# A change to a kernel

A Trainium2 kernel in Tile. Each change is traced through the code before it is run; then its result is given, and at the end why.

## The inputs

From the reference program:

~~~python
D_MODEL = 1024
BATCH = 1
SEQ = 2048
DEPTH = 1
MLA_HEADS = 4
MLA_NOPE = 128
MLA_ROPE = 64
MLA_V = 128
Q_LORA = D_MODEL // 4
KV_LORA = D_MODEL // 8
MLA_QK = MLA_NOPE + MLA_ROPE
MLA_WIDTH = MLA_HEADS * MLA_V
DIFF_HEADS = 4
DIFF_D = 64
DIFF_V = 2 * DIFF_D
DIFF_QK_WIDTH = DIFF_HEADS * 2 * DIFF_D
DIFF_WIDTH = DIFF_HEADS * DIFF_V
MIX_WIDTH = MLA_WIDTH + DIFF_WIDTH
IN_WIDTH = Q_LORA + KV_LORA + MLA_ROPE + 2 * DIFF_QK_WIDTH + DIFF_WIDTH
SPLITS = (Q_LORA, Q_LORA + KV_LORA, Q_LORA + KV_LORA + MLA_ROPE,
          Q_LORA + KV_LORA + MLA_ROPE + DIFF_QK_WIDTH,
          Q_LORA + KV_LORA + MLA_ROPE + 2 * DIFF_QK_WIDTH)
D_FF = 4 * D_MODEL
N_BUCKETS = 32
MAX_DISTANCE = 128
ROPE_THETA = 10000.0
EPS = 1e-6
Q_BLOCK = 128
kernel_name = "hybrid_mla_diffattn_encoder_layer"
_drawn_inputs = setup_inputs
def setup_inputs(seed: int = 0) -> dict:
    key = jax.random.key(seed)
    ks = jax.random.split(key, 24)
    f32 = jnp.float32
    def w(k, shape, fan_in):
        return jax.random.normal(k, shape, f32) * fan_in ** -0.5
    def gain(k, shape):
        return 1.0 + 0.02 * jax.random.normal(k, shape, f32)
    L = DEPTH
    return {
        "x": jax.random.normal(ks[0], (BATCH, SEQ, D_MODEL), f32),
        "attn_norm_w": gain(ks[1], (L, D_MODEL)),
        "w_in": w(ks[2], (L, D_MODEL, IN_WIDTH), D_MODEL),
        "q_a_norm_w": gain(ks[3], (L, Q_LORA)),
        "w_uq": w(ks[4], (L, Q_LORA, MLA_HEADS * MLA_QK), Q_LORA),
        "kv_a_norm_w": gain(ks[5], (L, KV_LORA)),
        "w_ukv": w(ks[6], (L, KV_LORA, MLA_HEADS * (MLA_NOPE + MLA_V)), KV_LORA),
        "mla_q_norm_w": gain(ks[7], (L, MLA_QK)),
        "mla_k_norm_w": gain(ks[8], (L, MLA_QK)),
        "diff_q_norm_w": gain(ks[9], (L, DIFF_D)),
        "diff_k_norm_w": gain(ks[10], (L, DIFF_D)),
        "lambda_q1": 0.1 * jax.random.normal(ks[11], (L, DIFF_D), f32),
        "lambda_k1": 0.1 * jax.random.normal(ks[12], (L, DIFF_D), f32),
        "lambda_q2": 0.1 * jax.random.normal(ks[13], (L, DIFF_D), f32),
        "lambda_k2": 0.1 * jax.random.normal(ks[14], (L, DIFF_D), f32),
        "diff_out_norm_w": gain(ks[15], (L, DIFF_V)),
        "w_out": w(ks[16], (L, MIX_WIDTH, D_MODEL), MIX_WIDTH),
        "mlp_norm_w": gain(ks[17], (L, D_MODEL)),
        "w_up": w(ks[18], (L, D_MODEL, D_FF), D_MODEL),
        "w_down": w(ks[19], (L, D_FF, D_MODEL), D_FF),
        "rel_bias": 0.5 * jax.random.normal(ks[20], (N_BUCKETS, DIFF_HEADS), f32),
    }
def setup_inputs(seed=0):
    import zlib
    import numpy as np
    out = dict(_drawn_inputs(seed))
    spreads = {}
    factors = {'q_a_norm_w': 8.0,
     'kv_a_norm_w': 8.0,
     'mla_q_norm_w': 8.0,
     'mla_k_norm_w': 8.0,
     'diff_q_norm_w': 4.787,
     'diff_k_norm_w': 4.698,
     'lambda_k2': 2.838,
     'diff_out_norm_w': 27.606,
     'mlp_norm_w': 9.249}
    for name, (base, spread) in spreads.items():
        noise = np.random.default_rng([zlib.crc32(name.encode()), seed]).standard_normal(out[name].shape)
        drawn = base * np.exp(spread * noise) if base else spread * noise
        out[name] = __import__('jax').numpy.asarray(drawn.astype(out[name].dtype))
    for name, factor in factors.items():
        out[name] = (out[name] * factor).astype(out[name].dtype)
    return out
~~~

## The kernel

This version passes the check below. Parts that the changes do not touch are left out, as marked.

~~~python
import math
import re
from contextlib import ExitStack
import numpy as np
import concourse.bass as bass
import concourse.tile as tile
from concourse import mybir
from concourse._compat import with_exitstack
F32 = mybir.dt.float32
F32R = mybir.dt.float32r
F16 = mybir.dt.float16
BF16 = mybir.dt.bfloat16
AF = mybir.ActivationFunctionType
ALU = mybir.AluOpType
AX = mybir.AxisListType.X
P = 128
S = 2048
D = 1024
NT = S // P
KD = D // P
CQ, CKV, RP = 256, 128, 64
GA = CQ + CKV + RP
IN_W = GA + 3 * 512
H = 4
FF = 4096
NFF = FF // P
EPS = 1e-6
LAM_INIT = 0.8 - 0.6 * math.exp(0.0)
SB, OB = 7, 1
QS = 2.0 ** 11
PS_ = 2.0 ** 12
VS = 2.0 ** 13
NPAIR = NFF // 2
GP = 2
PAIRS = {1: (0, 0), 2: (1, 1), 3: (6, 2), 4: (2, 6), 5: (3, 3), 6: (4, 4), 7: (5, 5)}
TOK = re.compile(r"([a-zA-Z]+?)(\d+)(['\"]?)(\d*)")
def _f(ap):
    return ap.bitcast(F32)
@with_exitstack
def encoder_layer(ctx: ExitStack, tc: tile.TileContext, a, out, stop=None):
    nc = tc.nc
    pool = ctx.enter_context(tc.tile_pool(name="sb", bufs=1))
    work = ctx.enter_context(tc.tile_pool(name="wk", bufs=1))
    psum = ctx.enter_context(tc.tile_pool(name="ps", bufs=1, space=bass.MemoryType.PSUM))
    drp = ctx.enter_context(tc.tile_pool(name="dr", bufs=1, space=bass.MemoryType.DRAM))
    const_pad = 48
    uid = [0]
    def nm(s):
        uid[0] += 1
        return f"{s}_{uid[0]}"
    BUFS = {"L": 7, "W": 22, "P": 8, "X4": 3, "N2": 6}
    def sb(tag, shape, dt=F32):
        return work.tile(shape, dt, tag=tag, name=nm(tag), bufs=BUFS[tag])
    def const(name, shape, dt=F32):
        return pool.tile(shape, dt, tag=name, name=name, bufs=1)
    def small(tag, shape, bufs=2, dt=F32):
        return pool.tile(shape, dt, tag=tag, name=nm(tag), bufs=bufs)
    turn = [0]
    def ps():
        turn[0] += 1
        return pso() if turn[0] % 8 == 0 else ps1()
    def ps1():
        return psum.tile([P, 512], F32, tag="D", name=nm("D"), bufs=SB)
    def pso():
        return psum.tile([P, 512], F32, tag="O", name=nm("O"), bufs=OB)
    def dram(name, shape, dt=F32):
        return drp.tile(shape, dt, tag=name, name=name)
    NOSYNC = mybir.DependencyInfo(mybir.DependencyClass.NoSync, mybir.DependencyReason.DATA)
    last = {}
    def ordered(ins):
        e = ins.ins.engine
        if e in last:
            tc.add_manual_dep(ins.ins, last[e].name, NOSYNC, reason="order")
        last[e] = ins.ins
    fence = {}
    def behind(*ins):
        for i in ins:
            f = fence.get(i.ins.engine)
            if f is not None:
                tc.add_manual_dep(i.ins, f.name, NOSYNC, reason="order")
    def set_fence(*ins):
        for i in ins:
            fence[i.ins.engine] = i.ins
    chain = [True]
    def dma(o, i):
        ins = nc.sync.dma_start(o, i)
        if chain[0]:
            ordered(ins)
    act = nc.scalar.activation
    mm = nc.tensor.matmul
    V = nc.vector
    G = nc.gpsimd
    def split(h, l, src, scale=None):
        hv = _f(h) if h.dtype == F32R else h
        if scale is None:
            return act(h, src, AF.Copy), V.tensor_tensor(l, src, hv, ALU.subtract)
        return act(h, src, AF.Copy, scale=scale), V.scalar_tensor_tensor(l, src, scale, hv, ALU.mult, ALU.subtract)
    def mm3(o, ah, al, bh, bl, first, last, more=False):
        return [
            mm(o, ah, bh, start=first, stop=False, skip_group_check=more),
            mm(o, ah, bl, start=False, stop=False, skip_group_check=more),
            mm(o, al, bh, start=False, stop=last, skip_group_check=more),
        ]
    def gscale(o, i, sc):
        return G.tensor_scalar(o, i, sc, 0.0, ALU.mult, ALU.add)
    root = []
    def rsqrt(o, d, tag, n):
        t = small(tag + "t", [P, n])
        u = small(tag + "u", [P, n])
        V.reciprocal(t, d)
        root.append(act(o, t, AF.Sqrt))
        V.tensor_tensor(u, o, o, ALU.mult)
        V.tensor_tensor(u, u, d, ALU.mult)
        V.tensor_scalar(u, u, -0.5, 1.5, ALU.mult, ALU.add)
        V.tensor_tensor(o, o, u, ALU.mult)
        return t
# ... lines 117 to 120 left out
    W_AT, W_QA, W_KV, W_ML, W_DO = 0, 8, 10, 11, 19
    def vec_setup():
        dma(wvec[:, W_QA : W_QA + 2], a["q_a_norm_w"].rearrange("o (k p) -> p (o k)", p=P))
        dma(wvec[:, W_KV : W_KV + 1], a["kv_a_norm_w"].rearrange("o (k p) -> p (o k)", p=P))
        dma(wvec[:, W_ML : W_ML + 8], a["mlp_norm_w"].rearrange("o (k p) -> p (o k)", p=P))
        dma(wvec[:, W_DO : W_DO + 1], a["diff_out_norm_w"].rearrange("o (k p) -> p (o k)", p=P))
# ... lines 127 to 135 left out
    NORMS = (("mla_q_norm_w", "mla_k_norm_w"), ("diff_q_norm_w", "diff_k_norm_w"))
    wr = []
    def attn_loads():
        wr.append(sb("N2", [P, 2, 256]))
        for j, (q, k) in enumerate(NORMS):
            n = (192, 64)[j]
            o = (0, 192)[j]
            dma(wr[0][:, 0, o : o + n], a[q].rearrange("o d -> (o d)").partition_broadcast(P))
            dma(wr[0][:, 1, o : o + n], a[k].rearrange("o d -> (o d)").partition_broadcast(P))
        dma(rb_b, a["rel_bias"].rearrange("b h -> (b h)").partition_broadcast(P))
# ... lines 146 to 189 left out
    hcD = [dram(f"hcD{i}", [P, 7, 2, 512], F16) for i in range(4)]
# ... lines 191 to 249 left out
    def load_wA():
        for q in range(4):
            raw = sb("P", [P, 2, GA])
            dma(raw, w_in[:, 2 * q : 2 * q + 2, 0:GA])
            wh = sb("W", [P, 2, GA], F32R)
            wl = sb("W", [P, 2, GA], F32R)
            for k in range(2):
                wA.append((wh[:, k, :], wl[:, k, :], raw[:, k, :]))
    def split_w(ws, w0):
        for k, (wh, wl, raw) in enumerate(ws):
            split(wh, wl, raw, wvec[:, w0 + k : w0 + k + 1])
    wU = []
    def load_wu():
        for src, n in ((a["w_uq"][0, 0:P, :], 768), (a["w_uq"][0, P : 2 * P, :], 768), (a["w_ukv"][0], D)):
            raw = sb("P", [P, n])
            dma(raw, src)
            wU.append((sb("W", [P, n], F32R), sb("W", [P, n], F32R), raw))
    wB, rawB = {}, {}
    def load_wB(g, q):
        raw = rawB[g, q] = sb("P" if 4 * g + q < 10 else "X4", [P, 2, 512])
        c0 = GA + 512 * g
        dma(raw, w_in[:, 2 * q : 2 * q + 2, c0 : c0 + 512])
# ... lines 272 to 274 left out
            w = sb("L", [P, 2, 2, 512], F32R)
# ... lines 276 to 295 left out
    def load_x(t):
        xt = sb("X4", [P, D])
        ins = nc.sync.dma_start(xt, x_ap[t])
        if chain[0]:
            ordered(ins)
        else:
            set_fence(ins)
        return xt
    def make_xT(xt):
        xh = sb("W", [P, KD, P], F32R)
        xl = sb("W", [P, KD, P], F32R)
        for hf in range(2):
            pt = ps()
            for k in range(4):
                c = 4 * hf + k
                nc.tensor.transpose(pt[:, k * P : (k + 1) * P], xt[:, c * P : (c + 1) * P], ident)
            v = pt.rearrange("p (k c) -> p k c", k=4)
            s = split(xh[:, 4 * hf : 4 * hf + 4, :], xl[:, 4 * hf : 4 * hf + 4, :], v)
            set_fence(*s)
        return xh, xl
    def junk(n):
        return sb("N2", [P, n], BF16)
# ... lines 318 to 320 left out
        act(junk(D), xt, AF.Square, accum_out=st[:, 0:1])
# ... lines 322 to 336 left out
        cT = sb("X4", [P, 2, 3, P], F32R)
# ... lines 338 to 357 left out
        zq = sb("W", [P, H, 192])
# ... lines 359 to 368 left out
        kr2 = sb("W", [P, 2, 512])
# ... lines 370 to 386 left out
        rs = small("rsA", [P, 12])
# ... lines 388 to 393 left out
        tq = tm[:, 0:H, :]
# ... lines 395 to 413 left out
    def weigh(v, c0, c1):
        w = wrow[:, c0:c1].unsqueeze(1).to_broadcast([P, v.shape[1], c1 - c0])
        G.tensor_tensor(v, v, w, ALU.mult)
    def flat(v):
        return v.rearrange("p a b c -> p (a b c)")
    def sweepA_keys(t, zq, kp, rot):
        tok = slice(t * P, (t + 1) * P)
        st = sb("N2", [P, H, 2, P], F16)
        split(st[:, :, 0], st[:, :, 1], kp, QS)
        dma(flat(kA[tok]), flat(st))
        st = sb("N2", [P, H, 2, RP], F16)
        split(st[:, :, 0], st[:, :, 1], rot, QS)
        dma(kR[tok].rearrange("t h c -> t (h c)"), flat(st))
    def sweepA_queries(t, zq, kp, rot):
        tok = slice(t * P, (t + 1) * P)
        weigh(zq, 0, 192)
        st = sb("N2", [P, H, 2, P], F16)
        split(st[:, :, 0], st[:, :, 1], zq[:, :, 0:P])
        dma(qA[tok, :, 0:2, :].rearrange("t h i c -> t h (i c)"), st.rearrange("p h i c -> p h (i c)"))
        st = sb("N2", [P, H, 2, 2, RP], F16)
        split(st[:, :, 0], st[:, :, 1], zq[:, :, P:192].unsqueeze(2).to_broadcast([P, H, 2, RP]))
        dma(qA[tok, :, 2:4, :].rearrange("t h i c -> t h (i c)"), st.rearrange("p h i g c -> p h (i g c)"))
# ... lines 436 to 456 left out
        rs = small("rsB", [P, 8])
# ... lines 458 to 477 left out
    TAIL = S - 3 * P
# ... lines 479 to 481 left out
    def keys(d, h):
        if d == 0:
            parts = [(("n", 0), kA[:, h, 0]), (("n", 1), kA[:, h, 1]), ("r", kR[:, h])]
        else:
            parts = [(("ab"[j % 2], j // 2), kB[:, h, j]) for j in range(4)]
        for n, src in parts:
            t = kv[d, h][n] = sb("W", [P, S], F16)
            yield t, src
    def turn_in(o, src):
        return nc.sync.dma_start_transpose(o, src)
    def load_band(h):
        b = kv[1, h]["band"] = sb("N2", [P, 384])
        dma(b, bandD[h][127 : 127 + 128 * 511].rearrange("(p j) -> p j", j=511)[:, 0:384])
    def load_cols(tiles, c0, c1):
        for t, src in tiles:
            turn_in(t[:, c0:c1].unsqueeze(1), src[c0:c1])
    def raw_v(d, h, q, tag):
        src = vD[d][:, h * P : (h + 1) * P].rearrange("(k p) d -> p k d", p=P)
        raw = sb(tag, [P, 8, P])
        behind(nc.sync.dma_start(raw, src[:, 8 * q : 8 * q + 8, :]))
        return raw
    def split_v(d, h, sl, raw):
        v = sb("W", [P, 8, 2, P], F16)
        split(v[:, :, 0, :], v[:, :, 1, :], raw, vsc[:, 4 * d + h : 4 * d + h + 1])
        sl.setdefault("v", []).append(v)
    def load_q(d, h, g):
        c = slice(512 * g, 512 * g + 512)
        q = sb("X4", [P, 4, 512], F16)
        behind(turn_in(q, (qA, qB)[d][c, h].rearrange("t j c -> t (j c)")))
        return q
    def tile_of(t):
        return (t - 1) % NT
# ... lines 514 to 524 left out
    def split_group(g):
        for q in range(4 if (g, 0) not in wB else 0):
            split_wB(g, q)
    def lower(t):
        if t < NT:
            fr[t] = sweepA_front(xs.pop(t), xT[t])
# ... lines 531 to 606 left out
        def __init__(self, passes, sg, lns, qt, band, sm):
            self.passes, self.sg, self.lns, self.qt, self.band, self.sm = passes, sg, lns, qt, band, sm
            self.nmx = small("nmx", [P, 8], 4)
            self.n = 0
            self.ch = []
            self.p = []
        def scores(self, c):
            s = ps1()
            kc = slice(512 * c, 512 * c + 512)
            for j, (st, mv) in enumerate(self.passes):
                ordered(mm(s, st, mv[:, kc], start=j == 0, stop=j == len(self.passes) - 1))
            self.ch.append(s)
# ... lines 619 to 632 left out
        def shift(self):
            self.nm = small("nm1", [P, 1], 4)
            ordered(V.tensor_reduce(self.nm, self.nmx[:, 0 : self.n], AX, ALU.max, negate=True))
            ordered(V.tensor_scalar(self.nm, self.nm, self.sg, self.lns, ALU.mult, ALU.add))
        def exp(self, c):
            if c % 2 == 0:
                self.p.append(sb("P", [P, 1024]))
            o = self.p[-1][:, 512 * (c % 2) : 512 * (c % 2) + 512]
            last_exp[:] = [act(o, self.ch[c], AF.Exp, bias=self.nm, scale=self.sg, accum_out=self.sm[:, c : c + 1])]
            ordered(last_exp[0])
    class Step:
        def __init__(self, h, qt, q, sl):
# ... lines 645 to 664 left out
            self.hl, self.pT, self.o = [None] * 2, [None] * 2, [None] * 2
        def sums(self, d):
            s1, r = self.s1[d], self.r[d]
            ordered(V.tensor_reduce(s1, self.sm[d], AX, ALU.add))
            ordered(V.reciprocal(r, s1))
            if d:
                self.cc = small("cc", [P, 1], 3)
                ordered(V.scalar_tensor_tensor(self.cc, s1[:, 0:1], neglam, r[:, 1:2], ALU.mult, ALU.mult))
        def rows(self, d):
            r = self.r[d]
            ordered(G.tensor_tensor(r[:, 0:1], r[:, 0:1], vin[:, H * d + self.h : H * d + self.h + 1], ALU.mult))
        def diff(self, hf):
            p1, p2 = self.soft[1].p[hf], self.soft[2].p[hf]
            ordered(V.scalar_tensor_tensor(p1, p2, self.cc, p1, ALU.mult, ALU.add))
        def hi(self, d, hf):
            if hf == 0:
                self.hl[d] = sb("L", [P, 2, S], F16)
            o = self.hl[d][:, 0, 1024 * hf : 1024 * hf + 1024]
            if d:
                ordered(act(o, self.soft[d].p[hf], AF.Copy))
            else:
                ordered(gscale(o, self.soft[d].p[hf], 1.0))
        def lo(self, d, hf):
            c = slice(1024 * hf, 1024 * hf + 1024)
            hl = self.hl[d]
            ordered(G.tensor_tensor(hl[:, 1, c], self.soft[d].p[hf], hl[:, 0, c], ALU.subtract))
        def transpose(self, d):
            self.pT[d] = sb("L", [P, 2 * NT, P], F16)
            set_fence(nc.sync.dma_start_transpose(self.pT[d], self.hl[d].rearrange("p i k -> p (i k)")))
        def pv(self, d, part, parts):
            if part == 0:
                self.o[d] = pso()
            od = self.o[d][:, 0:P]
            n = NT // parts
            for kb in range(part * n, part * n + n):
                v = self.sl[d]["v"][kb // 8][:, kb % 8]
                hT_, lT_ = self.pT[d][:, kb, :], self.pT[d][:, NT + kb, :]
                ordered(mm(od, hT_, v[:, 0], start=kb == 0, stop=False))
                ordered(mm(od, hT_, v[:, 1], start=False, stop=False))
                ordered(mm(od, lT_, v[:, 0], start=False, stop=kb == NT - 1))
        def store(self, d):
            ob = sb("N2", [P, P])
            ordered(act(ob, self.o[d][:, 0:P], AF.Copy, scale=self.r[d][:, 0:1]))
            dma(oD[self.qt][:, 4 * d + self.h, :], ob)
    PROG = """
# ... lines 710 to 741 left out
    OS = 2.0 ** 9
    def raw_wo(k):
        raw = sb("W", [P, D])
        behind(nc.sync.dma_start(raw, a["w_out"][0, k * P : (k + 1) * P, :]))
        return raw
    def spread(x):
        b = sb("N2", [P, P])
        V.tensor_copy(b, x.to_broadcast([P, P]))
        return b
    def across(o, b, floor=1e-30, pt=None):
        pt = ps1() if pt is None else pt
        ordered(mm(pt[:, 0:P], b, ident, start=True, stop=True))
        V.tensor_reduce(o, pt[:, 0:P], AX, ALU.max)
        V.tensor_scalar(o, o, floor, None, ALU.max)
    def wo_stat(k, raw):
        behind(V.tensor_reduce(wmx[:, k : k + 1], raw, AX, ALU.max, apply_absolute_value=True))
    wob = []
    def wo_front():
        behind(V.tensor_copy(fac[:, 0:H], vin[:, 0:H]))
        V.tensor_scalar(fac[:, H:KD], wf.to_broadcast([P, H]), 1.0 / OS, None, ALU.mult)
        V.tensor_tensor(womx, wmx, fac, ALU.mult)
        V.tensor_reduce(wot[:, 0:1], womx, AX, ALU.max, apply_absolute_value=True)
        wob.append(spread(wot[:, 0:1]))
    def wo_scale():
        across(wot[:, 0:1], wob.pop())
        V.reciprocal(wot[:, 1:2], wot[:, 0:1])
        V.tensor_scalar(wsc, fac, wot[:, 1:2], 2.0 ** 14, ALU.mult, ALU.mult)
        V.tensor_scalar(kin, wot[:, 0:1], 2.0 ** -14, None, ALU.mult)
    def split_wo(k, raw):
        w = sb("W", [P, 2, D], F16)
        behind(*split(w[:, 0], w[:, 1], raw, wsc[:, k : k + 1]))
        wo.append((w[:, 0], w[:, 1]))
    raww = []
    def wo_step(qt):
        raw = raww.pop() if raww else None
        if qt != KD:
            raww.append(raw_wo(qt if qt < KD else qt - KD - 1))
        if 0 < qt <= KD:
            wo_stat(qt - 1, raw)
        if qt == KD:
            wo_front()
        elif qt == KD + 1:
            wo_scale()
        elif qt > KD + 1:
            split_wo(qt - KD - 2, raw)
    def loads(h):
        ks = [x for d in (1, 0) for x in keys(d, h)]
        for qt in range(NT):
            if qt % 2 and ks:
                t, src = ks.pop(0)
                behind(turn_in(t.unsqueeze(1), src))
            if qt in VQ:
                i = VQ.index(qt)
                split_v(i // 2, h, kv[i // 2, h], raw_v(i // 2, h, i % 2, "P"))
            if qt == NT - 1:
                load_band(h)
            yield
    hT = {}
    w_up = a["w_up"].rearrange("o (k p) f -> p (o k) f", p=P)
    acc = {}
    def ml_setup():
        w = wvec[:, W_ML : W_ML + KD]
        V.tensor_reduce(mlx[:, 1:2], w, AX, ALU.max, apply_absolute_value=True)
        across(mlx[:, 0:1], spread(mlx[:, 1:2]))
        V.reciprocal(mlx[:, 1:2], mlx[:, 0:1])
        V.tensor_scalar(w, w, mlx[:, 1:2], 2.0 ** 8, ALU.mult, ALU.mult)
    def out_load(t):
        ot = sb("X4", [P, 2 * H, P])
        dma(ot, oD[t])
        st = small("stO", [P, 4])
        jk = sb("N2", [P, 512], BF16)
        for h in range(H):
            i = act(jk[:, P * h : P * h + P], ot[:, H + h, :], AF.Square, accum_out=st[:, h : h + 1])
            if t != ORDER[0]:
                behind(i)
        return ot, st
    def out_scale(ot, st):
        V.tensor_scalar(st, st, 1.0 / P, EPS, ALU.mult, ALU.add)
        rs = small("rsO", [P, 4])
        rsqrt(rs, st, "nO", 4)
        behind(root[-1])
        V.tensor_scalar(rs, rs, OS, None, ALU.mult)
        for h in range(H):
            gscale(ot[:, H + h, :], ot[:, H + h, :], rs[:, h : h + 1])
        return ot
    def out_front(ot, first=False):
        mix = sb("W", [P, 2, KD, P], F16)
        mh, ml = mix[:, 0], mix[:, 1]
        for hf in range(2):
            pt = ps()
            for k in range(4):
                ordered(nc.tensor.transpose(pt[:, k * P : (k + 1) * P], ot[:, 4 * hf + k, :], ident))
            h, l = mh[:, 4 * hf : 4 * hf + 4], ml[:, 4 * hf : 4 * hf + 4]
            v = pt.rearrange("p (k c) -> p k c", k=4)
            if first and hf == 0:
                V.tensor_copy(h, v)
                V.tensor_tensor(l, v, h, ALU.subtract)
            else:
                split(h, l, v)
            yield mh, ml
    def out_mid(t, j, mh, ml, hfs=(0, 1)):
        if j == 0 and hfs[0] == 0:
            acc[t] = sb("P", [P, D])
            behind(nc.sync.dma_start(acc[t], x_ap[t]))
        if hfs[0] == 0:
            sums[j] = ps()
        po = sums[j]
        c = slice(512 * j, 512 * j + 512)
        for k in range(4 * hfs[0], 4 * hfs[-1] + 4):
            for i in mm3(po, mh[:, k, :], ml[:, k, :], wo[k][0][:, c], wo[k][1][:, c], k == 0, k == KD - 1):
                ordered(i)
        if hfs[-1]:
            V.scalar_tensor_tensor(acc[t][:, c], po, kin, acc[t][:, c], ALU.mult, ALU.add)
    sums = {}
    ys = {}
    def out_norm(t):
        x2 = acc.pop(t)
        dma(x2D[t], x2)
        act(sb("N2", [P, D], BF16), x2, AF.Square, accum_out=ssq[:, t : t + 1])
        v = small("msX", [P, 1])
        V.tensor_scalar(v, ssq[:, t : t + 1], 1.0 / D, EPS, ALU.mult, ALU.add)
        rs = small("rsX", [P, 1])
        rsqrt(rs, v, "nX", 1)
        y = ys[t] = sb("P", [P, D])
        V.tensor_scalar(y, x2, rs, None, ALU.mult)
    stage = {}
    def combine_rows(b1, b2, put):
        b11, b21, b12, b22 = b1[:, 0], b1[:, 1], b2[:, 0], b2[:, 1]
        s = sb("P", [P, 2, 512])
        t1, t2 = s[:, 0], s[:, 1]
        G.tensor_tensor(t1, b12, b11, ALU.subtract)
        put(0, b11)
        G.tensor_tensor(t2, b22, t1, ALU.subtract)
        put(1, b21)
        G.tensor_tensor(b12, b22, b12, ALU.subtract)
        put(2, b22)
        put(3, t1)
        G.tensor_tensor(b21, b21, t2, ALU.subtract)
        put(4, t2)
        put(5, b12)
        put(6, b21)
    def out_back(t):
        y = ys.pop(t)
        if t == 0:
            for i in range(7):
                b = sb("L", [P, 2, 4, 512], F16)
                hT[0, i] = b[:, 0], b[:, 1]
        st = stage[t] = sb("P", [P, 2, 512])
        for hf in range(2):
            pt = ps()
            for k in range(4):
                c = 4 * hf + k
                ordered(nc.tensor.transpose(pt[:, k * P : (k + 1) * P], y[:, c * P : (c + 1) * P], ident))
            for k in range(4):
                c = W_ML + 4 * hf + k
                act(st[:, hf, k * P : k * P + P], pt[:, k * P : k * P + P], AF.Copy, scale=wvec[:, c : c + 1])
        if t < 8:
            return
        tq = t % 4
        def put(i, x):
            if t < 12:
                split(hT[0, i][0][:, tq], hT[0, i][1][:, tq], x)
            else:
                o = sb("N2", [P, 2, 512], F16)
                split(o[:, 0], o[:, 1], x)
                dma(hcD[tq][:, i].rearrange("p l c -> p (l c)"), o.rearrange("p l c -> p (l c)"))
        combine_rows(stage.pop(t - 8), stage.pop(t), put)
    ORDER = [t for i in range(8) for t in (i, i + 8)]
    def out_proj():
        order = ORDER
        ot = {0: out_scale(*loaded)}
        last_wo = raww + [raw_wo(KD - 1)]
        front = out_front(ot.pop(0), True)
        mix = next(front)
        for j in range(2):
            out_mid(order[0], j, *mix, (0,))
        for k, raw in enumerate(last_wo):
            split_wo(KD - 2 + k, raw)
        yield
        next(front)
        ot[1] = out_scale(*out_load(order[1]))
        for i, t in enumerate(order):
            if i + 2 < NT:
                ot[i + 2] = out_scale(*out_load(order[i + 2]))
            hfs = (0, 1)[i == 0 :]
            out_mid(t, 0, *mix, hfs)
            nxt = list(out_front(ot.pop(i + 1))) if i + 1 < NT else [None]
            out_mid(t, 1, *mix, hfs)
            mix = nxt[-1]
            if i == 1:
                ml_setup()
            if i >= 1:
                out_back(order[i - 1])
            out_norm(t)
            if i == 3:
                down_load(0, "W")
            if i == 4:
                down_max(0)
                rawd.clear()
            for p, j in enumerate((7, 9, 13)):
                if i == j:
                    up_load(p, "W" if p < 2 else "X4")
                if i == j + 1:
                    up_stat(p)
                if i == j + 2 and p < 2:
                    up_scale(p)
                    up_weights(p)
            yield
        out_back(order[-1])
    SLOT = (0, 1, 5, 2, 3, 4, 6)
    raws, sqs, wup = {}, {}, {}
    rawd, dmx, dsc = {}, {}, {}
    def up_load(p, tag):
        raws[p] = [sb(tag, [P, 2, 512]) for _ in range(2)]
        for i, r in enumerate(raws[p]):
            f = 2 * p + i
            dma(r.rearrange("p h (k f) -> p (h k) f", f=P), w_up[:, :, f * P : (f + 1) * P])
    def up_stat(p):
        q = sqs[p] = sb("N2", [P, 2 * P], BF16)
        for i, r in enumerate(raws[p]):
            sq = sb("N2", [P, KD, P], BF16)
            act(sq, r.rearrange("p h (k f) -> p (h k) f", f=P), AF.Square)
            with nc.allow_low_precision("a bound"):
                V.tensor_reduce(q[:, i * P : i * P + P], sq.rearrange("p k f -> p f k"), AX, ALU.add)
    def up_scale(p, pt=None):
        pt = ps() if pt is None else pt
        ordered(mm(pt[:, 0 : 2 * P], onesb, sqs[p], start=True, stop=True))
        t = small("usc", [P, 4])
        V.tensor_reduce(t[:, 0:1], pt[:, 0 : 2 * P], AX, ALU.max)
        V.tensor_scalar(t[:, 0:1], t[:, 0:1], 1.02, 1e-12, ALU.mult, ALU.max)
        V.reciprocal(t[:, 1:2], t[:, 0:1])
        c = cwt[:, p : p + 1]
        act(c, t[:, 1:2], AF.Sqrt, scale=2.0 ** 26)
        V.reciprocal(t[:, 2:3], c)
        V.tensor_tensor(gpt[:, p : p + 1], t[:, 2:3], t[:, 2:3], ALU.mult)
    def up_weights(p):
        ra, rb_ = raws.pop(p)
        w = wup[p] = [sb("W", [P, 2, 2, 512], F16) for _ in range(4)]
        c = cwt[:, p : p + 1]
        w1b, w2b, w1a, w2a = rb_[:, 0], rb_[:, 1], ra[:, 0], ra[:, 1]
        s = sb("N2", [P, 512])
        G.tensor_tensor(s, w1b, w2b, ALU.add)
        split(w[0][:, :, 0], w[0][:, :, 1], ra, c)
        G.tensor_tensor(w1b, w1a, w1b, ALU.subtract)
        split(w[1][:, 0, 0], w[1][:, 0, 1], s, c)
        G.tensor_tensor(s, s, w1a, ALU.subtract)
        split(w[2][:, :, 0], w[2][:, :, 1], rb_, c)
        G.tensor_tensor(w2a, w2a, s, ALU.subtract)
        split(w[1][:, 1, 0], w[1][:, 1, 1], s, c)
        split(w[3][:, 0, 0], w[3][:, 0, 1], w2a, c)
    def down_load(g, tag):
        n = 2 if tag == "L" else 1
        ts = [sb(tag, [P, n, 2, 512]) for _ in range(2 * GP // n)]
        rawd[g] = [ts[i // n][:, i % n] for i in range(2 * GP)]
        for i, r in enumerate(rawd[g]):
            f = 2 * GP * g + i
            dma(r.rearrange("p h c -> p (h c)"), a["w_down"][0, f * P : (f + 1) * P, :])
    def down_max(g):
        m = dmx[g] = small("dmx", [P, 2 * GP])
        for i, r in enumerate(rawd[g]):
            V.tensor_reduce(m[:, i : i + 1], r.rearrange("p h c -> p (h c)"), AX, ALU.max, apply_absolute_value=True)
    qnext = []
    VQ = (2, 6, 10, 15)
    prev = prev2 = None
    for h in range(H):
        ahead = loads(h + 1) if h + 1 < H else iter(())
        for qt in range(NT):
            n = NT * h + qt
            if qt % 4 == 0 and n:
                qs = qnext.pop(), load_q(1, h, qt // 4)
            fetch = [lambda: next(ahead, None), lambda: None]
            if qt % 4 == 2 and n + 2 < NT * H:
                fetch[1] = lambda: qnext.append(load_q(0, *divmod(n // 4 + 1, 4)))
            if h == H - 1:
                fetch[0] = lambda: wo_step(qt)
            if h == H - 1 and qt == NT - 1:
                loaded = out_load(ORDER[0])
            cur = Step(h, qt, list(qs), [kv[d, h] for d in range(2)])
            run(PROG, (cur, prev, prev2), fetch)
            prev2, prev = prev, cur
            if h == 0 and qt == 0:
                v_scales()
                for i in range(4):
# ... lines 1025 to 1028 left out
    rest = out_proj()
    next(rest)
    for _ in range(2):
        run(PROG, (None, prev, prev2))
        prev2, prev = prev, None
        next(rest)
    for _ in rest:
        pass
    out_ap = out.rearrange("b (t p) d -> (b t) p d", p=P)
    def block(bank, lefts, rights, first):
        n = len(lefts)
        for k, ((ah, al), (bh, bl)) in enumerate(zip(lefts, rights)):
            for i in mm3(bank, ah, al, bh, bl, first and k == 0, k == n - 1, not first):
                ordered(i)
    US = 2.0 ** -19
    bank = [ps() for _ in range(8)]
    def up_step(n, c, p, hook):
        X, Y, Z = bank[3 * (n % 2) : 3 * (n % 2) + 3]
        w = wup[p]
        def prod(bank, n, first):
            ia, ib = PAIRS[n]
            s, i = divmod(SLOT[ia], 2)
            bh, bl = hT[c, ib]
            block(
                bank,
                [(w[s][:, i, 0, k * P : k * P + P], w[s][:, i, 1, k * P : k * P + P]) for k in range(4)],
                [(bh[:, :, k * P : k * P + P], bl[:, :, k * P : k * P + P]) for k in range(4)],
                first,
            )
        ca, cb = sb("X4", [P, 2, 512]), sb("P", [P, 2, 512])
        u11, u21, u12, u22 = ca[:, 0], ca[:, 1], cb[:, 0], cb[:, 1]
        def square(x):
            act(x, x, AF.Relu)
            act(x, x, AF.Square)
        prod(X, 1, True)
        act(u11, X, AF.Copy, scale=US)
        prod(Z, 5, True)
        act(u22, Z, AF.Copy, scale=US)
        prod(X, 6, False)
        act(u12, X, AF.Copy, scale=US)
        prod(Y, 2, True)
        V.scalar_tensor_tensor(u11, Y, US, u11, ALU.mult, ALU.add)
        square(u11)
        prod(X, 7, False)
        V.scalar_tensor_tensor(u22, X, US, u22, ALU.mult, ALU.add)
        square(u22)
        hook()
        prod(Z, 3, False)
        V.scalar_tensor_tensor(u12, Z, US, u12, ALU.mult, ALU.add)
        V.scalar_tensor_tensor(u12, u12, 0.0, u12, ALU.max, ALU.mult)
        prod(X, 4, False)
        act(u21, X, AF.Relu, scale=US)
        act(u21, u21, AF.Square)
        s = sb("P", [P, 2, 512])
        dst = uD[p // GP][4 * c : 4 * c + 4, :, p % GP].rearrange("t p i l c -> p t (i l c)")
        def put(i, x, n=2):
            o = sb("P" if n == 2 else "N2", [P, 4, n, 2, P], F16)
            h, l = (o[:, :, :, j].rearrange("p t i c -> p i t c") for j in range(2))
            v = x.rearrange("p i (t c) -> p i t c", t=4)
            act(h, v, AF.Copy)
            V.tensor_tensor(l, v, h, ALU.subtract)
            dma(dst[:, :, 2 * P * i : 2 * P * (i + n)], o.rearrange("p t i l c -> p t (i l c)"))
        G.tensor_tensor(s[:, 0], u12, u22, ALU.add)
        G.tensor_tensor(u12, u11, u12, ALU.subtract)
        G.tensor_tensor(s[:, 1], s[:, 0], u11, ALU.subtract)
        put(4, cb)
        put(2, s)
        put(0, ca)
        G.tensor_tensor(u21, u21, s[:, 1], ALU.subtract)
        put(6, ca[:, 1:2], 1)
    def down_front(g):
        m = dmx[g]
        for q in range(GP):
            V.tensor_scalar(m[:, 2 * q : 2 * q + 2], m[:, 2 * q : 2 * q + 2], gpt[:, GP * g + q : GP * g + q + 1], None, ALU.mult)
        t = small("dmt", [P, 1])
        V.tensor_reduce(t, m, AX, ALU.max)
        dsc[g] = spread(t)
    def down_scale(g):
        o = small("dsc", [P, GP + 3])
        across(o[:, GP : GP + 1], dsc[g], pt=bank[6 if g == 0 else 0])
        V.reciprocal(o[:, GP + 1 : GP + 2], o[:, GP : GP + 1])
        V.tensor_scalar(o[:, 0:GP], gpt[:, GP * g : GP * g + GP], o[:, GP + 1 : GP + 2], 2.0 ** 13, ALU.mult, ALU.mult)
        V.tensor_scalar(o[:, GP + 1 : GP + 2], o[:, GP : GP + 1], mlx[:, 0:1], 2.0 ** 9, ALU.mult, ALU.mult)
        V.tensor_scalar(o[:, GP + 2 : GP + 3], o[:, GP + 1 : GP + 2], mlx[:, 0:1], None, ALU.mult)
        dsc[g] = o
    wdn = {}
    def down_weights(g):
        t = [sb("L", [P, 2, GP, 2, 512], F16) for _ in range(3)] + [sb("W", [P, 1, GP, 2, 512], F16)]
        w = wdn[g] = [t[s // 2][:, s % 2] for s in SLOT]
        r = rawd.pop(g)
        for q in range(GP):
            ra, rb_ = r[2 * q : 2 * q + 2]
            c = dsc[g][:, q : q + 1]
            b11, b12, b21, b22 = ra[:, 0], ra[:, 1], rb_[:, 0], rb_[:, 1]
            s = sb("X4", [P, 2, 512])
            t1, t2 = s[:, 0], s[:, 1]
            def put(i, x):
                split(w[i][:, q, 0], w[i][:, q, 1], x, c)
            G.tensor_tensor(t1, b12, b11, ALU.subtract)
            put(0, b11)
            G.tensor_tensor(t2, b22, t1, ALU.subtract)
            put(3, t1)
            G.tensor_tensor(b12, b22, b12, ALU.subtract)
            put(4, t2)
            put(1, b21)
            G.tensor_tensor(b21, b21, t2, ALU.subtract)
            put(5, b12)
            put(2, b22)
            put(6, b21)
    us = {}
    def down_u(g, taus, tag="P"):
        for t in taus:
            if tag == "L":
                u = sb("L", [P, GP, 7, 2, P], F16)
                us[t] = [u[:, q] for q in range(GP)]
            else:
                us[t] = [sb(tag, [P, 7, 2, P], F16) for _ in range(GP)]
            for q, u in enumerate(us[t]):
                dma(u.rearrange("p i l c -> p (i l c)"), uD[g][t, :, q].rearrange("p i l c -> p (i l c)"))
    accs = {}
    def down_accs(taus):
        for t in taus:
            accs[t] = []
            for tt in (t, t + 8):
                x = sb("W", [P, D])
                dma(x, x2D[tt])
                accs[t] += [x[:, 0:512], x[:, 512:D]]
    TURN = ({"X": 0, "Z": 2, "Y": 4}, {"X": 6, "Z": 4, "Y": 2})
    def down_steps(g, n, taus, hook):
        part = {}
        bk = {(t, b): bank[TURN[n % 2][b] + i] for i, t in enumerate(taus) for b in "XYZ"}
        w, lam = wdn[g], dsc[g][:, GP + 2 : GP + 3]
        def prod(t, name, n, first):
            ia, ib = PAIRS[n]
            u, s = us[t], SLOT[ia]
            block(
                bk[t, name],
                [(u[q][:, s, 0], u[q][:, s, 1]) for q in range(GP)],
                [(w[ib][:, q, 0], w[ib][:, q, 1]) for q in range(GP)],
                first,
            )
        def keep(t, name, to):
            part[t, to] = x = sb("N2", [P, 512])
            act(x, bk[t, name], AF.Copy, scale=lam)
        def add(t, name, to):
            x = accs[t][to]
            V.scalar_tensor_tensor(x, bk[t, name], lam, x, ALU.mult, ALU.add)
            if (t, to) in part:
                G.tensor_tensor(x, x, part.pop((t, to)), ALU.add)
        for name, n, first, then, to in (
            ("X", 1, True, keep, 0),
            ("Z", 5, True, keep, 3),
            ("X", 6, False, keep, 1),
            ("Y", 2, True, add, 0),
            ("X", 7, False, add, 3),
            ("Z", 3, False, add, 1),
            ("X", 4, False, add, 2),
        ):
            if n == 4:
                hook()
            for t in taus:
                prod(t, name, n, first)
                then(t, name, to)
    steps = [(p, c) for c in range(2) for p in range(4)]
    steps += [(p, c) for p in range(4, NPAIR - 2) for c in range(2)]
    steps += [(p, c) for c in range(2) for p in range(NPAIR - 2, NPAIR)]
    fresh = [p if i < 8 or (p, 0) == (p, c) else None for i, (p, c) in enumerate(steps)] + [None] * 3
    for i in range(7):
        b = [sb("W", [P, 4, 512], F16) for _ in range(2)]
        hT[1, i] = b
        for l in range(2):
            for tq in range(4):
                dma(b[l][:, tq], hcD[tq][:, i, l])
    scaled = {0, 1}
    last_step = len(steps) - 1
    for n, (p, c) in enumerate(steps):
        nxt, nxt2, nxt3 = fresh[n + 1 : n + 4]
        if n and nxt is not None:
            up_weights(nxt)
        if nxt3 is not None:
            up_load(nxt3, "P")
        if n == 2:
            down_front(0)
        if n == last_step - 1:
            down_load(0, "L")
        if n == last_step:
            down_weights(0)
            down_u(0, (0, 1), "L")
        def hook():
            if nxt2 is not None and nxt2 not in scaled:
                up_scale(nxt2, bank[6 + n % 2])
                scaled.add(nxt2)
            if n == 3:
                down_scale(0)
        up_step(n, c, p, hook)
        if nxt3 is not None and nxt3 not in sqs:
            up_stat(nxt3)
        if (p, 0) not in steps[n + 1 :] and (p, 1) not in steps[n + 1 :] or n < 8:
            wup.pop(p)
    hT.clear()
    NG = NPAIR // GP
    TS = [(0, 1), (2, 3), (4, 5), (6, 7)]
    for g in range(NG):
        for i, taus in enumerate(TS):
            if g == 0:
                down_accs(taus)
            if i < 3 or g + 1 < NG:
                down_u(*((g, TS[i + 1]) if i < 3 else (g + 1, TS[0])))
            if g + 1 < NG:
                if i == 0:
                    down_load(g + 1, "W")
                if i == 2:
                    down_weights(g + 1)
            def hook():
                if i == 1 and g + 1 < NG:
                    down_scale(g + 1)
            down_steps(g, i, taus, hook)
            if i == 0 and g + 1 < NG:
                down_max(g + 1)
                down_front(g + 1)
            if g == NG - 1:
                for t in taus:
                    for j, x in enumerate(accs[t]):
                        dma(out_ap[t + 8 * (j // 2)][:, 512 * (j % 2) : 512 * (j % 2) + 512], x)
        wdn.pop(g)
_INS = [
    "x", "attn_norm_w", "w_in", "q_a_norm_w", "w_uq", "kv_a_norm_w", "w_ukv", "mla_q_norm_w", "mla_k_norm_w",
# ... lines 1256 to 1258 left out
def _shape_constants():
# ... lines 1260 to 1278 left out
    for r in range(32):
        kb, part = r % 16, r // 16
        far[kb, r] = 1.0
        for qb in range(NT):
            if kb < qb - 1:
                m[r, part, qb] = 1.0
            elif kb > qb + 1:
                m[r, 2 + part, qb] = 1.0
    c["c_farmask"] = m
    c["c_far"] = far
    return c
def kernel(**inputs):
# ... lines 1291 to 1298 left out
    for name, v in given.items():
        arrays[f"in_{name}_dram"] = v
        args[name] = nc.dram_tensor(f"in_{name}_dram", v.shape, _mybir.dt.from_np(v.dtype), kind="ExternalInput").ap()
    out = nc.dram_tensor("out_0_dram", (1, S, D), F32, kind="ExternalOutput").ap()
# ... lines 1303 to 1307 left out
~~~

## The check

Each version is built for the chip and then run in the instruction-level simulator with its race detector on. The run must end, and the outputs must be finite and agree with the reference within bounds. A version can fail by a data race, a semaphore race, a deadlock, NaN or inf, wrong values, a read of memory that it has not written, or a refusal by the build. The simulator fills memory that was never written with NaN and refuses most reads of bytes that still belong to an earlier tile. Tile gives a tile its slot at its first write; tiles of one tag take their slots in the order in which the code first writes them, while other ready work may be reordered; a deadlock over slots is found when the kernel is built.

## Change 1, to the kernel above

~~~diff
--- before.py
+++ after.py
@@ -862,23 +862,41 @@
         V.tensor_scalar(v, ssq[:, t : t + 1], 1.0 / D, EPS, ALU.mult, ALU.add)
         rs = small("rsX", [P, 1])
         rsqrt(rs, v, "nX", 1)
-        y = ys[t] = sb("P", [P, D])
-        V.tensor_scalar(y, x2, rs, None, ALU.mult)
+        ys[t] = x2
+        V.tensor_scalar(x2, x2, rs, None, ALU.mult)
     stage = {}
+    behind_products, last_step = [], 4 * NPAIR // 2 - 1
+    def tick(n):
+        for _ in range(n):
+            while behind_products:
+                try:
+                    next(behind_products[0])
+                    break
+                except StopIteration:
+                    behind_products.pop(0)
+    def drain(upto=None):
+        while behind_products and (upto is None or upto in behind_products):
+            tick(1)
     def combine_rows(b1, b2, put):
         b11, b21, b12, b22 = b1[:, 0], b1[:, 1], b2[:, 0], b2[:, 1]
         s = sb("P", [P, 2, 512])
         t1, t2 = s[:, 0], s[:, 1]
         G.tensor_tensor(t1, b12, b11, ALU.subtract)
         put(0, b11)
+        yield
         G.tensor_tensor(t2, b22, t1, ALU.subtract)
         put(1, b21)
+        yield
         G.tensor_tensor(b12, b22, b12, ALU.subtract)
         put(2, b22)
+        yield
+        G.tensor_tensor(b21, b21, t2, ALU.subtract)
         put(3, t1)
-        G.tensor_tensor(b21, b21, t2, ALU.subtract)
+        yield
         put(4, t2)
+        yield
         put(5, b12)
+        yield
         put(6, b21)
     def out_back(t):
         y = ys.pop(t)
@@ -905,7 +923,7 @@
                 o = sb("N2", [P, 2, 512], F16)
                 split(o[:, 0], o[:, 1], x)
                 dma(hcD[tq][:, i].rearrange("p l c -> p (l c)"), o.rearrange("p l c -> p (l c)"))
-        combine_rows(stage.pop(t - 8), stage.pop(t), put)
+        behind_products.append(combine_rows(stage.pop(t - 8), stage.pop(t), put))
     ORDER = [t for i in range(8) for t in (i, i + 8)]
     def out_proj():
         order = ORDER
@@ -925,29 +943,31 @@
                 ot[i + 2] = out_scale(*out_load(order[i + 2]))
             hfs = (0, 1)[i == 0 :]
             out_mid(t, 0, *mix, hfs)
+            tick(2)
             nxt = list(out_front(ot.pop(i + 1))) if i + 1 < NT else [None]
+            if i >= 2:
+                out_back(order[i - 2])
+            tick(1)
             out_mid(t, 1, *mix, hfs)
             mix = nxt[-1]
             if i == 1:
                 ml_setup()
-            if i >= 1:
-                out_back(order[i - 1])
             out_norm(t)
+            tick(2)
             if i == 3:
                 down_load(0, "W")
             if i == 4:
-                down_max(0)
-                rawd.clear()
-            for p, j in enumerate((7, 9, 13)):
+                behind_products.append(down_max(0))
+            for p, j in enumerate((4, 7, 13)):
                 if i == j:
                     up_load(p, "W" if p < 2 else "X4")
                 if i == j + 1:
-                    up_stat(p)
-                if i == j + 2 and p < 2:
+                    behind_products.append(up_stat(p))
+                if i == j + 3 and p < 2:
                     up_scale(p)
-                    up_weights(p)
+                    behind_products.append(up_weights(p))
             yield
-        out_back(order[-1])
+        out_back(order[-2])
     SLOT = (0, 1, 5, 2, 3, 4, 6)
     raws, sqs, wup = {}, {}, {}
     rawd, dmx, dsc = {}, {}, {}
@@ -961,6 +981,7 @@
         for i, r in enumerate(raws[p]):
             sq = sb("N2", [P, KD, P], BF16)
             act(sq, r.rearrange("p h (k f) -> p (h k) f", f=P), AF.Square)
+            yield
             with nc.allow_low_precision("a bound"):
                 V.tensor_reduce(q[:, i * P : i * P + P], sq.rearrange("p k f -> p f k"), AX, ALU.add)
     def up_scale(p, pt=None):
@@ -982,12 +1003,16 @@
         s = sb("N2", [P, 512])
         G.tensor_tensor(s, w1b, w2b, ALU.add)
         split(w[0][:, :, 0], w[0][:, :, 1], ra, c)
+        yield
         G.tensor_tensor(w1b, w1a, w1b, ALU.subtract)
         split(w[1][:, 0, 0], w[1][:, 0, 1], s, c)
+        yield
         G.tensor_tensor(s, s, w1a, ALU.subtract)
         split(w[2][:, :, 0], w[2][:, :, 1], rb_, c)
+        yield
         G.tensor_tensor(w2a, w2a, s, ALU.subtract)
         split(w[1][:, 1, 0], w[1][:, 1, 1], s, c)
+        yield
         split(w[3][:, 0, 0], w[3][:, 0, 1], w2a, c)
     def down_load(g, tag):
         n = 2 if tag == "L" else 1
@@ -1000,6 +1025,9 @@
         m = dmx[g] = small("dmx", [P, 2 * GP])
         for i, r in enumerate(rawd[g]):
             V.tensor_reduce(m[:, i : i + 1], r.rearrange("p h c -> p (h c)"), AX, ALU.max, apply_absolute_value=True)
+            yield
+        if g == 0:
+            rawd.pop(g)
     qnext = []
     VQ = (2, 6, 10, 15)
     prev = prev2 = None
@@ -1041,8 +1069,9 @@
             for i in mm3(bank, ah, al, bh, bl, first and k == 0, k == n - 1, not first):
                 ordered(i)
     US = 2.0 ** -19
+    drain()
     bank = [ps() for _ in range(8)]
-    def up_step(n, c, p, hook):
+    def up_step(n, c, p, hook, per):
         X, Y, Z = bank[3 * (n % 2) : 3 * (n % 2) + 3]
         w = wup[p]
         def prod(bank, n, first):
@@ -1062,23 +1091,33 @@
             act(x, x, AF.Square)
         prod(X, 1, True)
         act(u11, X, AF.Copy, scale=US)
+        tick(per)
         prod(Z, 5, True)
         act(u22, Z, AF.Copy, scale=US)
+        tick(per)
         prod(X, 6, False)
         act(u12, X, AF.Copy, scale=US)
+        tick(per)
         prod(Y, 2, True)
         V.scalar_tensor_tensor(u11, Y, US, u11, ALU.mult, ALU.add)
         square(u11)
+        tick(per)
         prod(X, 7, False)
         V.scalar_tensor_tensor(u22, X, US, u22, ALU.mult, ALU.add)
         square(u22)
+        tick(per)
         hook()
         prod(Z, 3, False)
         V.scalar_tensor_tensor(u12, Z, US, u12, ALU.mult, ALU.add)
         V.scalar_tensor_tensor(u12, u12, 0.0, u12, ALU.max, ALU.mult)
+        tick(per)
         prod(X, 4, False)
         act(u21, X, AF.Relu, scale=US)
         act(u21, u21, AF.Square)
+        tick(per)
+        behind_products.insert(len(behind_products) if n == last_step else 0, up_rest(c, p, ca, cb))
+    def up_rest(c, p, ca, cb):
+        u11, u21, u12, u22 = ca[:, 0], ca[:, 1], cb[:, 0], cb[:, 1]
         s = sb("P", [P, 2, 512])
         dst = uD[p // GP][4 * c : 4 * c + 4, :, p % GP].rearrange("t p i l c -> p t (i l c)")
         def put(i, x, n=2):
@@ -1091,10 +1130,14 @@
         G.tensor_tensor(s[:, 0], u12, u22, ALU.add)
         G.tensor_tensor(u12, u11, u12, ALU.subtract)
         G.tensor_tensor(s[:, 1], s[:, 0], u11, ALU.subtract)
+        yield
         put(4, cb)
+        yield
         put(2, s)
+        yield
         put(0, ca)
         G.tensor_tensor(u21, u21, s[:, 1], ALU.subtract)
+        yield
         put(6, ca[:, 1:2], 1)
     def down_front(g):
         m = dmx[g]
@@ -1116,25 +1159,25 @@
         t = [sb("L", [P, 2, GP, 2, 512], F16) for _ in range(3)] + [sb("W", [P, 1, GP, 2, 512], F16)]
         w = wdn[g] = [t[s // 2][:, s % 2] for s in SLOT]
         r = rawd.pop(g)
-        for q in range(GP):
-            ra, rb_ = r[2 * q : 2 * q + 2]
+        sums = [sb("X4", [P, 2, 512]) for _ in range(GP)]
+        def put(q, i, x):
             c = dsc[g][:, q : q + 1]
-            b11, b12, b21, b22 = ra[:, 0], ra[:, 1], rb_[:, 0], rb_[:, 1]
-            s = sb("X4", [P, 2, 512])
-            t1, t2 = s[:, 0], s[:, 1]
-            def put(i, x):
-                split(w[i][:, q, 0], w[i][:, q, 1], x, c)
-            G.tensor_tensor(t1, b12, b11, ALU.subtract)
-            put(0, b11)
-            G.tensor_tensor(t2, b22, t1, ALU.subtract)
-            put(3, t1)
-            G.tensor_tensor(b12, b22, b12, ALU.subtract)
-            put(4, t2)
-            put(1, b21)
-            G.tensor_tensor(b21, b21, t2, ALU.subtract)
-            put(5, b12)
-            put(2, b22)
-            put(6, b21)
+            split(w[i][:, q, 0], w[i][:, q, 1], x, c)
+        for j in range(7):
+            for q in range(GP):
+                ra, rb_ = r[2 * q : 2 * q + 2]
+                b11, b12, b21, b22 = ra[:, 0], ra[:, 1], rb_[:, 0], rb_[:, 1]
+                t1, t2 = sums[q][:, 0], sums[q][:, 1]
+                if j == 0:
+                    G.tensor_tensor(t1, b12, b11, ALU.subtract)
+                elif j == 1:
+                    G.tensor_tensor(t2, b22, t1, ALU.subtract)
+                elif j == 2:
+                    G.tensor_tensor(b12, b22, b12, ALU.subtract)
+                elif j == 4:
+                    G.tensor_tensor(b21, b21, t2, ALU.subtract)
+                put(q, *((0, b11), (3, t1), (4, t2), (1, b21), (5, b12), (2, b22), (6, b21))[j])
+                yield
     us = {}
     def down_u(g, taus, tag="P"):
         for t in taus:
@@ -1189,6 +1232,7 @@
             for t in taus:
                 prod(t, name, n, first)
                 then(t, name, to)
+                tick(1)
     steps = [(p, c) for c in range(2) for p in range(4)]
     steps += [(p, c) for p in range(4, NPAIR - 2) for c in range(2)]
     steps += [(p, c) for c in range(2) for p in range(NPAIR - 2, NPAIR)]
@@ -1199,36 +1243,47 @@
         for l in range(2):
             for tq in range(4):
                 dma(b[l][:, tq], hcD[tq][:, i, l])
-    scaled = {0, 1}
+    scaled, made = {0, 1}, {}
     last_step = len(steps) - 1
     for n, (p, c) in enumerate(steps):
         nxt, nxt2, nxt3 = fresh[n + 1 : n + 4]
+        if n in made:
+            drain(made[n])
         if n and nxt is not None:
-            up_weights(nxt)
+            made[n + 1] = up_weights(nxt)
+            behind_products.append(made[n + 1])
         if nxt3 is not None:
             up_load(nxt3, "P")
+            if nxt3 not in sqs:
+                made[nxt3, "stat"] = up_stat(nxt3)
+                behind_products.append(made[nxt3, "stat"])
         if n == 2:
             down_front(0)
         if n == last_step - 1:
             down_load(0, "L")
         if n == last_step:
-            down_weights(0)
+            made["down"] = down_weights(0)
+            behind_products.append(made["down"])
             down_u(0, (0, 1), "L")
         def hook():
+            if n == 0:
+                out_back(ORDER[-1])
+                tick(1)
             if nxt2 is not None and nxt2 not in scaled:
+                if (nxt2, "stat") in made:
+                    drain(made[nxt2, "stat"])
                 up_scale(nxt2, bank[6 + n % 2])
                 scaled.add(nxt2)
             if n == 3:
                 down_scale(0)
-        up_step(n, c, p, hook)
-        if nxt3 is not None and nxt3 not in sqs:
-            up_stat(nxt3)
+        up_step(n, c, p, hook, 4 if n in (0, last_step) else 2)
         if (p, 0) not in steps[n + 1 :] and (p, 1) not in steps[n + 1 :] or n < 8:
             wup.pop(p)
     hT.clear()
     NG = NPAIR // GP
     TS = [(0, 1), (2, 3), (4, 5), (6, 7)]
     for g in range(NG):
+        drain(made["down"])
         for i, taus in enumerate(TS):
             if g == 0:
                 down_accs(taus)
@@ -1238,14 +1293,16 @@
                 if i == 0:
                     down_load(g + 1, "W")
                 if i == 2:
-                    down_weights(g + 1)
+                    made["down"] = down_weights(g + 1)
+                    behind_products.append(made["down"])
             def hook():
                 if i == 1 and g + 1 < NG:
+                    drain()
+                    down_front(g + 1)
                     down_scale(g + 1)
             down_steps(g, i, taus, hook)
             if i == 0 and g + 1 < NG:
-                down_max(g + 1)
-                down_front(g + 1)
+                behind_products.append(down_max(g + 1))
             if g == NG - 1:
                 for t in taus:
                     for j, x in enumerate(accs[t]):
~~~

### Trace

1. Inventory of the diff, in order.
 - `out_norm`: `y` no longer gets its own "P" tile; `x2` is scaled in place and kept as `ys[t]`.
 - New `behind_products`, `tick`, `drain`, and `last_step = 4 * NPAIR // 2 - 1`.
 - `combine_rows` becomes a generator with six yields, and `b21 - t2` moves before `put(3, t1)`; `out_back` queues it instead of running it.
 - `out_proj`: `out_back(order[i - 2])` replaces `order[i - 1]`, ticks of 2, 1 and 2 are added, loads move to (4, 7, 13), and the tail is `out_back(order[-2])`.
 - `up_stat`, `up_weights`, `down_max` and `down_weights` become generators.
 - `drain()` runs before `bank`; `up_step` takes `per` and ticks; its tail becomes `up_rest`.
 - `down_weights` interleaves q, with `GP` "X4" tiles; `down_steps` ticks.
 - Step loop: `made`, drains, and `out_back(ORDER[-1])` in `hook` at n == 0.
 - Final loop: `drain(made["down"])`, with `down_front` moved into the hook.

2. In-place `x2`. `dma(x2D[t], x2)` and the Square read it before `V.tensor_scalar(x2, x2, rs, ...)` writes it. Both precede the write in program order on the same tile, so Tile's WAR tracking orders them. x2D still gets the unscaled rows. The fp32 SBUF tile with a [P,1] scalar is a legal VectorE operand. Closed.

3. The constant: 4 * 16 // 2 - 1 = 31. `steps` has 8 + 20 + 4 = 32 entries, so the later `len(steps) - 1` is also 31. The closure value agrees.

4. The reordered combine: `put(1, b21)` precedes `G.tensor_tensor(b21, b21, t2, ...)`, and `put(6, b21)` follows it. `put(3, t1)` does not read b21, so its value is unaffected. Harmless.

5. Is up_stat(0) finished when `up_scale(0)` reads `sqs[0]` at i = 7?
 - Trip 4 queues `down_max`. Trip 5 spends two ticks on it, queues combine 9, then spends three more: two on down_max and one that ends it and starts combine 9.
 - up_stat(0) is queued at the end of trip 5. Trip 6 gives combine 9 its five remaining yields.
 - Trip 7: the first tick ends combine 9 and reaches up_stat's first yield, the second reaches its second yield, and the third finishes it and starts combine 10. `up_scale(0)` comes later in that trip.
 - For p = 1: up_weights(0) is queued at trip 7 and up_stat(1) at trip 8; both finish in trip 9, before `up_scale(1)` at i = 10. `down_max(0)` is also long over before `down_front(0)` at n = 2.

6. "P" slots (8). In a trip of `out_proj`: one new acc and two waiting `ys` make 3, two stage tiles and the combine's s make 3, and a next stage makes 7. At n = 0: stage[7], two raws of p = 3, cb, stage[15], and the combine's s make 6. After the hook come 1 + 4 + 4 ticks and the combine has six yields, so it ends before `up_rest` is inserted. The count stays within 8; the omitted `run` affects the earliest trips and is not judged.

7. Which calls transpose which row block? ORDER is 0, 8, 1, 9, ..., 7, 15. Trips 2 to 15 call `out_back` on order[0] to order[13] (the last is t = 14). The tail calls order[14] = 7. Row block 15 is left for `hook` at n = 0. `drain()` before `bank` flushes everything queued so far, which covers t = 8 to 14 and not 15.

8. Where does t = 15 write, and who reads it? In `out_back`, `tq = t % 4` is 3 and `t < 12` is false, so `put` does `dma(hcD[tq][:, i].rearrange(...), ...)` with hcD[3], for i = 0 to 6. This is the only printed writer of hcD[3]: t = 12, 13 and 14 fill hcD[0], hcD[1] and hcD[2], while t = 8 to 11 go to `hT[0, i]`.

9. The reader is `dma(b[l][:, tq], hcD[tq][:, i, l])`, inside `for i in range(7)`, for l in 0, 1 and tq in 0 to 3. That loop stands before `for n, (p, c) in enumerate(steps)` and the diff leaves it there.
 - First trip, i = 0, l = 0, tq = 3: it reads hcD[3][:, 0, 0].
 - Last trip, i = 6, l = 1, tq = 3: it reads hcD[3][:, 6, 1].
 - The writers are traced only later, inside `up_step(0, ...)` at `hook()`, where `out_back(ORDER[-1])` queues the combine and `tick(1)` starts it.

10. Could Tile's tracking pull the write ahead of the read? Tile derives dependencies from access history in trace order, so an earlier-traced load and a later-traced store form a WAR pair: the store waits for the load. Both sides also pass through `dma`, which calls `ordered` where `chain[0]` holds. Nothing reverses them. Does the c = 1 use at n = 4 reload the tiles? `prod` takes `hT[c, ib]`, the same `b` tiles, and no later line refills them.

11. Could hcD[3] hold something earlier? It is declared by `dram(f"hcD{i}", ...)`, its own tag, bufs 1. Lines 191 to 249 are omitted, but the printed flow gives hcD to `out_back` only. In the version before the change, `out_back(order[-1])` ran at the end of `out_proj`, hence before these loads; that call was the supplier and is gone. The load therefore takes bytes never written.

12. A second place in the same hook: `out_back` calls `ps()` twice after `bank` took eight tiles. By the hook, bank[0], bank[2] and bank[1] have been written, and the two `pt` tiles are written before bank[3] to bank[7], so "D" slots remain. If bank[0] or bank[1] is the single "O" tile, one `pt` is "O" too and would wait on a bank tile that lives on. The `turn` count depends on omitted lines, so this stays open.

13. Remaining places. `drain(made[n])` precedes `w = wup[p]` for every weight set deferred in the step loop. `drain(made[nxt2, "stat"])` precedes its `up_scale`. `drain()` precedes `down_front(g + 1)`. `uD[0]`: the n = 31 step works on p = 15, which is uD[7], so the early `down_u(0, (0, 1), "L")` does not depend on that deferred tail.

14. Weighing. The read of hcD[3] in steps 8 to 11 holds on every schedule, since it lies in trace order. The PSUM slot question in step 12 is only possible. The forecast is a read of never-written DRAM, with a slot deadlock as the lesser alternative.

Verdict before the run: it reads memory that it has not written, or goes out of bounds (chance of passing: 5 in 100).

### Result

The version deadlocked.

~~~text
DeadlockException: Deadlock detected!
Tile L_4423_26674 (needed by I-26676, InstDMACopy from kernel.py::86) is waiting for a slot of tag 'L' of pool 'wk' (bufs=7); all of that tag's slots are held by L_3679_20398, L_3680_20399, L_3681_20400, L_3682_20401, L_3683_20402, L_3684_20403, L_3685_20404.
Tile P_4068_22766 (needed by I-22767, InstActivation from kernel.py::1127) is waiting for a slot of tag 'P' of pool 'wk' (bufs=8); all of that tag's slots are held by P_4027_22416, P_4028_22417, P_4046_22586, P_4047_22587, P_4049_22591, P_4061_22737, P_4062_22738, P_4067_22762.
If the tiles on a line above must be live at the same time, raise bufs= for their tag or give some of them another tag.
  line 1360, in kernel: with _tile.TileContext(nc, schedule_with_timeline_sim=True) as tc:
~~~

## Trying a fix

The L line is downstream: L_3679 to L_3685 are the c = 0 `hT` tiles, still needed by `up_step`. Counting `nm` calls, P_4068 is the first `o` of `up_rest` for n = 1, traced in n = 2. Its eight holders are raws of p = 3 (4027, 4028), reloaded raws of p = 0 (4046, 4047) and p = 1 (4061, 4062), cb of n = 1 (4049) and s (4067). Only `up_weights(3)` frees 4027 and 4028, but it is queued behind `up_rest`; its "N2" s also comes after that of `put(6, ...)`, which needs the blocked puts. Inserting `up_rest` at the front of the queue set this off. The repair tried here is to run the weights first and keep both deferred. Separately, steps 8 to 11 hold: the hcD[3] loads must follow row block 15.

~~~diff
--- before.py
+++ after.py
@@ -1238,19 +1238,22 @@
     steps += [(p, c) for c in range(2) for p in range(NPAIR - 2, NPAIR)]
     fresh = [p if i < 8 or (p, 0) == (p, c) else None for i, (p, c) in enumerate(steps)] + [None] * 3
-    for i in range(7):
-        b = [sb("W", [P, 4, 512], F16) for _ in range(2)]
-        hT[1, i] = b
-        for l in range(2):
-            for tq in range(4):
-                dma(b[l][:, tq], hcD[tq][:, i, l])
+    def late_rows():
+        for i in range(7):
+            b = [sb("W", [P, 4, 512], F16) for _ in range(2)]
+            hT[1, i] = b
+            for l in range(2):
+                for tq in range(4):
+                    dma(b[l][:, tq], hcD[tq][:, i, l])
     scaled, made = {0, 1}, {}
     last_step = len(steps) - 1
     for n, (p, c) in enumerate(steps):
         nxt, nxt2, nxt3 = fresh[n + 1 : n + 4]
+        if n == 1:
+            late_rows()
         if n in made:
             drain(made[n])
         if n and nxt is not None:
             made[n + 1] = up_weights(nxt)
-            behind_products.append(made[n + 1])
+            behind_products.insert(0, made[n + 1])
         if nxt3 is not None:
             up_load(nxt3, "P")
~~~

With the weights first, two raws are released before `up_rest` takes s and o: four raws, two cb, s and o fill exactly 8 "P" slots. Fourteen ticks cover weights, rest and stat each step. At n = 1 the combine of row block 15 is fully traced, so the moved loads read written rows, ahead of their use at n = 4; "W" holds 14 + 8 = 22. The zero margin in both tags, and a fault hidden in the down phase, are the risks. Chance of passing: 79 in 100.

The patched version passed the check.

The run confirms that the build no longer deadlocks and the outputs agree; it was not run on a chip. The patch cures the fault for the check, keeping both generators deferred. It gives up running the previous tail ahead of the weights, and the hcD loads before n = 0. Neither hunk was tested alone. The sentence above that blames inserting `up_rest` at the front is wrong: the ticks of n = 1 had emptied the queue, so an append would have put it in the same place. The weights came behind it because `behind_products.append(made[n + 1])` queued them one trip later, after `up_rest` of n = 1 was already waiting. `late_rows()` relies on tick counts; a drain of row block 15's combine before it would secure it.

## Why change 1 failed

The rule, from the check's text, is that tiles of one tag are first written in code order, while other ready work may be reordered. A release that stands later in the code is therefore lost when it depends on the blocked write, through data, through the order of a tag or through an order that the code fixes itself, as `ordered` does. Here it does: `up_weights(3)` needs its "N2" tile `s` to finish reading the raws, and that tile comes after the "N2" tile of `put(6, ...)`, which waits for the blocked "P" puts. Before the change each step's tail ran inline, and `up_weights(nxt)` followed it before `up_load`, so the raws had left before more came in.

The second fault has its own rule. Tile orders accesses as the code traces them: a load traced before the first write of its bytes waits for nothing, and the simulator fills such memory with NaN. Before the change, `out_back(order[-1])` wrote hcD[3] at the end of `out_proj`, ahead of the loads.

On a chip. The build stops while the instructions are being ordered, so no program exists and nothing reaches a chip.

On a chip. The build stops while the instructions are being ordered, so no program exists and nothing reaches a chip.

The trace in hindsight. Step 6 is where it went wrong. It counted the "P" tag in `out_proj` and at n = 0, then wrote "The count stays within 8"; steps n = 1 and n = 2 were never counted. It also left the y of block 15 out of the n = 0 sum, which reaches at most 7, not 6. Step 13 saw that `drain(made[n])` precedes `w = wup[p]`, but not that the deferred weights also keep their raws alive.

Steps 8 to 11 read the trace order of hcD[3] correctly, but the build stopped before any simulation, so that read was not run. The patched version does not have it: it loads at n = 1, once the ticks of n = 0 have finished the combine. Step 14 ranked it first without completing the slot count. The hook's `ps()` calls of step 12 remain in the patched version, which passed.

To carry over. When work that frees a tag's tiles is deferred into a queue, recount that tag's slots for the first several trips in the new code order, and check that the freeing work does not depend in any way, for example through data, an `add_manual_dep` edge or the order of any tag, on work that must wait for a slot of the same tag.
